# A change to a kernel

A Trainium2 kernel in Tile. Each change is traced through the code before it is run; then its result is given, and at the end why.

## The inputs

From the reference program:

~~~python
D_MODEL = 1024
BATCH = 1
SEQ = 1024
DEPTH = 1
HEAD_DIM = 64
N_ATTN_HEADS = 16
D_ATTN = N_ATTN_HEADS * HEAD_DIM
N_RWKV_HEADS = D_MODEL // HEAD_DIM
D_RWKV = N_RWKV_HEADS * HEAD_DIM
ROPE_DIM = HEAD_DIM // 4
ROPE_THETA = 500000.0
DILATED_GROUPS = ((128, 1), (512, 4), (2048, 16))
BLOCK = 128
DECAY_LORA = 64
ICLR_LORA = 64
GATE_LORA = 128
D_FF = -(-8 * D_MODEL // (3 * 256)) * 256
RMS_EPS = 1e-6
GN_EPS = 64e-5
N_BRANCHES = 2
D_SHIFTED = 3 * D_RWKV + DECAY_LORA + ICLR_LORA + GATE_LORA
D_IN_PROJ = 3 * D_ATTN + D_SHIFTED + N_BRANCHES * D_MODEL
kernel_name = "hybrid_dilated_attn_rwkv7_block"
_drawn_inputs = setup_inputs
def setup_inputs(seed: int = 0) -> dict:
    key = jax.random.key(seed)
    ks = jax.random.split(key, 22)
    f32 = jnp.float32
    L = DEPTH
    def nrm(k, shape, scale):
        return jax.random.normal(k, shape, f32) * scale
    return {
        "x": nrm(ks[0], (BATCH, SEQ, D_MODEL), 1.0),
        "norm_mix_g": 1.0 + nrm(ks[1], (L, D_MODEL), 0.02),
        "w_in": nrm(ks[2], (L, D_MODEL, D_IN_PROJ), D_MODEL ** -0.5),
        "shift_mu": jax.random.uniform(ks[3], (L, D_SHIFTED), f32),
        "decay_w0": jax.random.uniform(ks[4], (L, D_RWKV), f32, -6.0, 1.0),
        "decay_w2": nrm(ks[5], (L, DECAY_LORA, D_RWKV), 0.1 * DECAY_LORA ** -0.5),
        "iclr_a0": nrm(ks[6], (L, D_RWKV), 0.1),
        "iclr_a2": nrm(ks[7], (L, ICLR_LORA, D_RWKV), 0.1 * ICLR_LORA ** -0.5),
        "gate_g2": nrm(ks[8], (L, GATE_LORA, D_RWKV), GATE_LORA ** -0.5),
        "k_k": 0.85 + nrm(ks[9], (L, D_RWKV), 0.02),
        "k_a": 1.0 + nrm(ks[10], (L, D_RWKV), 0.02),
        "r_k": nrm(ks[11], (L, N_RWKV_HEADS, HEAD_DIM), 0.1),
        "ln_x_w": 1.0 + nrm(ks[12], (L, D_RWKV), 0.02),
        "ln_x_b": nrm(ks[13], (L, D_RWKV), 0.02),
        "proj_attn": nrm(ks[14], (L, D_ATTN, D_MODEL), D_ATTN ** -0.5),
        "proj_rwkv": nrm(ks[15], (L, D_RWKV, D_MODEL), D_RWKV ** -0.5),
        "w_out": nrm(ks[16], (L, D_MODEL, D_MODEL), D_MODEL ** -0.5),
        "norm_ffn_g": 1.0 + nrm(ks[17], (L, D_MODEL), 0.02),
        "ffn_w_gate": nrm(ks[18], (L, D_MODEL, D_FF), D_MODEL ** -0.5),
        "ffn_w_up": nrm(ks[19], (L, D_MODEL, D_FF), D_MODEL ** -0.5),
        "ffn_w_down": nrm(ks[20], (L, D_FF, D_MODEL), D_FF ** -0.5),
        "norm_final_g": 1.0 + nrm(ks[21], (D_MODEL,), 0.02),
    }
def setup_inputs(seed=0):
    import zlib
    import numpy as np
    out = dict(_drawn_inputs(seed))
    spreads = {}
    factors = {'norm_mix_g': 4.18,
     'decay_w2': 64.0,
     'iclr_a0': 4.132,
     'iclr_a2': 4.331,
     'k_k': 200.0,
     'k_a': 8.0,
     'ln_x_w': 200.0,
     'ln_x_b': 200.0,
     'norm_ffn_g': 31.512,
     'norm_final_g': 20.729}
    for name, (base, spread) in spreads.items():
        noise = np.random.default_rng([zlib.crc32(name.encode()), seed]).standard_normal(out[name].shape)
        drawn = base * np.exp(spread * noise) if base else spread * noise
        out[name] = __import__('jax').numpy.asarray(drawn.astype(out[name].dtype))
    for name, factor in factors.items():
        out[name] = (out[name] * factor).astype(out[name].dtype)
    return out
~~~

## The kernel

This version passes the check below. Parts that the changes do not touch are left out, as marked.

~~~python
from contextlib import ExitStack
import numpy as np
import concourse.bass as bass
import concourse.tile as tile
from concourse import mybir
from concourse.masks import make_identity
F32 = mybir.dt.float32
F32R = mybir.dt.float32r
BF16 = mybir.dt.bfloat16
AF = mybir.ActivationFunctionType
ALU = mybir.AluOpType
PSUM = bass.MemoryType.PSUM
P = 128
S = 1024
DM = 1024
KT = DM // P
# ... lines 17 to 19 left out
HALF = 512
NF = 2816 // P
L = 64
NCH = HALF // L
# ... lines 24 to 29 left out
S1 = 0.7
SE = 0.6
PB = (4, 4)
GATES = ((0, 1, 2), {1: (3,), 3: (4,), 5: (5,), 7: (6,), 9: (7,), 11: (8,), 13: (9,), 14: (10, 11), 15: (12, 13, 14)}, {7: (15,)})
DECAY = float(np.exp(np.float64(-0.5)))
C_K, C_V, C_SH, C_LORA, C_GLO, C_GA, C_GB = 1024, 2048, 3072, 6144, 6272, 6400, 7424
def host_constants():
    half = 8
    inv = np.float32(500000.0) ** (-np.arange(half, dtype=np.float32) * np.float32(2.0 / 16))
    ang = np.arange(S, dtype=np.float32)[:, None] * inv.astype(np.float32)[None, :]
    cos, sin = np.cos(ang).astype(np.float32).T, np.sin(ang).astype(np.float32).T
    rc = np.ones((P, S), np.float32)
    rs = np.zeros((P, S), np.float32)
# ... lines 43 to 48 left out
    d = 7 * P + np.arange(P)[:, None] - np.arange(S)[None, :]
# ... lines 50 to 70 left out
VECS = [
    ("norm_mix_g", 0, 8), ("shift_mu", 8, 26), ("decay_w0", 34, 8), ("iclr_a0", 42, 8),
    ("k_k", 50, 8), ("k_a", 58, 8), ("r_k", 66, 8), ("ln_x_w", 74, 8), ("ln_x_b", 82, 8),
    ("norm_ffn_g", 90, 8),
# ... lines 75 to 80 left out
def mixed(*jobs):
    live = [[g, (e - s) / n, s + 0.5 * (e - s) / n] for g, n, s, e in jobs]
    while live:
        j = min(live, key=lambda j: j[2])
        j[2] += j[1]
        try:
            next(j[0])
        except StopIteration:
            live.remove(j)
            continue
        yield j[0]
def run(*jobs, first_only=False):
    n = jobs[0][1]
    for g in mixed(*jobs):
        if g is jobs[0][0]:
            n -= 1
            if first_only and n == 0:
                return
class K:
    def __init__(self, ctx, tc, a):
        self.ctx, self.tc, self.nc, self.a = ctx, tc, tc.nc, a
        pool = lambda n, b, **k: ctx.enter_context(tc.tile_pool(name=n, bufs=b, **k))
        self.const = pool("const", 1)
# ... lines 104 to 110 stand in the diff
        for i in range(4):
            nc.sync.dma_start(self.xt[i], a["x"][0, i * P : (i + 1) * P, :])
        self.ident = self.const.tile([P, P], F32, name="ident")
        make_identity(nc, self.ident)
        self.eps = self.const.tile([P, 2], F32, name="eps")
        nc.vector.memset(self.eps[:, 0:1], 1e-6)
        nc.vector.memset(self.eps[:, 1:2], 64e-5)
        self.vec = self.const.tile([P, NV], F32, name="vec")
        self.omu = self.const.tile([P, 26], F32, name="omu")
        self.oka = self.const.tile([P, 8], F32, name="oka")
        nc.scalar.preload_act_table_set("sqrt_and_others")
        for names, eng in ((VECS[:1], nc.sync), (VECS[1:], nc.gpsimd)):
            rows = self.wp.tile([P, P], F32, tag="wraw", name=f"rows{len(names)}", bufs=3)
            nc.vector.memset(rows, 0.0)
            for n, o, c in names:
                src = a[n].rearrange("l (c p) -> (l c) p", p=P) if n != "r_k" else a[n].rearrange(
                    "l (c x) d -> (l c) (x d)", x=2)
                eng.dma_start(rows[o : o + c, :], src)
            pt = self.psg.tile([P, HALF], F32, tag="g", name=f"pvec{len(names)}")
            nc.tensor.transpose(pt[:, :P], rows, self.ident)
            o, e = names[0][1], names[-1][1] + names[-1][2]
            nc.vector.tensor_copy(self.vec[:, o:e], pt[:, o:e])
        self.w_lora = self.weights(a["w_in"][0][:, C_LORA : C_LORA + P], "lora")
# ... lines 134 to 136 left out
        nc.vector.tensor_scalar(out=self.omu, in0=mu, scalar1=-1.0, scalar2=1.0, op0=ALU.mult, op1=ALU.add)
        ka = self.vec[:, V0["k_a"] : V0["k_a"] + 8]
        nc.vector.tensor_scalar(out=self.oka, in0=ka, scalar1=-1.0, scalar2=1.0, op0=ALU.mult, op1=ALU.add)
    def v(self, name, i):
        o = V0[name] + i
        return self.vec[:, o : o + 1]
    def rstd(self, pool, src, name):
        nc = self.nc
        junk = pool.tile([P, DM], F32, tag="nj", name=f"nj_{name}", bufs=1)
        st = pool.tile([P, 2], F32, tag="nst", name=f"nst_{name}", bufs=4)
        nc.scalar.activation(junk, src, AF.Square, accum_out=st[:, 0:1])
        nc.scalar.activation(st[:, 0:1], st[:, 0:1], AF.Sqrt, bias=self.eps[:, 0:1], scale=1.0 / DM)
        nc.vector.reciprocal(out=st[:, 1:2], in_=st[:, 0:1])
        return st[:, 1:2]
    def act(self, name, half):
        return [self.hp.tile([P, KT, HALF], F32R, tag=f"{x}{half}", name=f"{name}{x}{half}") for x in ("hi", "lo")]
    def to_features(self, xs, dst, half, gname, psum):
        nc = self.nc
        hi, lo = dst
        for f in range(KT):
            pt = psum.tile([P, HALF], F32, tag="tr", name=f"trf_{gname}_{half}_{f}")
            for j in range(4):
                nc.tensor.transpose(pt[:, j * P : (j + 1) * P], xs[j][:, f * P : (f + 1) * P], self.ident)
            g = self.v(gname, f)
            nc.scalar.activation(hi[:, f, :], pt, AF.Copy, scale=g)
            nc.vector.scalar_tensor_tensor(out=lo[:, f, :], in0=pt, scalar=g, in1=hi[:, f, :],
                                           op0=ALU.mult, op1=ALU.subtract)
    def weights(self, src, name, lo_eng=None):
        nc = self.nc
        src = src.rearrange("(k p) m -> p k m", p=P)
        out = []
        n = KT // 2
        for i in range(2):
            raw = self.wp.tile([P, n, P], F32, tag="wraw", name=f"wr_{name}_{i}", bufs=3)
            nc.sync.dma_start(raw, src[:, i * n : (i + 1) * n, :])
            whi = self.wp.tile([P, n, P], F32R, tag="whi", name=f"wh_{name}_{i}", bufs=3)
            wlo = self.wp.tile([P, n, P], F32R, tag="wlo", name=f"wl_{name}_{i}", bufs=3)
            nc.scalar.copy(whi, raw)
            (lo_eng or nc.vector).tensor_tensor(out=wlo, in0=raw, in1=whi, op=ALU.subtract)
            out += [(whi[:, k, :], wlo[:, k, :]) for k in range(n)]
        return out
    def gemm(self, w, act, half, name, psum=None):
        g = self.gemm_steps(w, act, half, name, psum)
        while True:
            try:
                next(g)
            except StopIteration as e:
                return e.value
    def gemm_steps(self, w, act, half, name, psum=None):
        nc = self.nc
        hi, lo = act[half]
        pg = (psum or self.psg).tile([P, HALF], F32, tag="g", name=f"pg_{name}_{half}")
        n = 3 * KT
        i = 0
        for k, (whi, wlo) in enumerate(w):
            for lw, rx in ((whi, hi), (whi, lo), (wlo, hi)):
                nc.tensor.matmul(pg, lw, rx[:, k, :], start=(i == 0), stop=(i == n - 1))
                i += 1
            if k % 2 == 1 and k < KT - 1:
                yield
        return pg
    def first_norm(self):
        nc, tc = self.nc, self.tc
        self.h = []
        with tc.tile_pool(name="n0", bufs=1) as pool, tc.tile_pool(name="n0p", bufs=3, space=PSUM) as ps:
            self.setup(pool)
            for half in range(2):
                xs = []
                for j in range(4):
                    i = half * 4 + j
                    xt = self.xt[i]
                    r = self.rstd(pool, xt, f"x{i}")
                    nc.vector.tensor_scalar(out=xt, in0=xt, scalar1=r, scalar2=None, op0=ALU.mult)
                    xs.append(xt)
                self.h.append(self.act("h", half))
                self.to_features(xs, self.h[half], half, "norm_mix_g", ps)
    def attention(self, oa, fill, ob, pb):
        nc, tc, a = self.nc, self.tc, self.a
        with ExitStack() as ctx:
            pool = lambda n, b, **k: ctx.enter_context(tc.tile_pool(name=n, bufs=b, reuse_waits="tile", **k))
# ... lines 217 to 229 left out
            for pr in range(NPAIR):
# ... lines 231 to 234 left out
                else:
                    rest = chain_of([self.gate_gemm(m) for m in fill.get(pr, ())] + [self.proj_rwkv(ob, pb)])
                    run((self.attn_soft(pr, oa), SOFT, 0.0, 0.4), (rest, 80, 0.0, 1.0), first_only=True)
        return rest
    def attn_gemm(self, pr):
        nc, sb, ps, h = self.nc, self.sb, self.ps, self.h
# ... lines 241 to 243 left out
        def put():
            if late:
                u, t = late.pop()
                pt = ps.tile([P, HALF], F32, tag="pt", name=f"ptv{pr}_{u}", bufs=2)
# ... lines 248 to 250 left out
                dst = vt[:, 4 * u : 4 * u + 4]
# ... lines 252 to 255 left out
        for u in range(2):
            pg = yield from self.later(self.gemm_steps(w, h, u, f"v{pr}"), put)
# ... lines 258 to 271 left out
    def attn_qk(self, pr, kind, off):
        nc, sb, h, stk = self.nc, self.sb, self.h, self.stk
        w_in = self.a["w_in"][0]
        w = self.weights(w_in[:, off + pr * P : off + (pr + 1) * P], f"{kind}{pr}", nc.gpsimd)
        for u in range(2):
            nm = f"{kind}{pr}_{u}"
            cs = slice(u * HALF, (u + 1) * HALF)
            pg = yield from self.gemm_steps(w, h, u, nm)
# ... lines 280 to 291 left out
            for hh in range(2):
                A, B = hh * HD, (1 - hh) * HD
                st = sb.tile([P, HALF], F32R, tag=f"st{kind}{hh}", name=f"st_{nm}_{hh}",
# ... lines 295 to 307 left out
        nc, sb, ps, nbias, stk = self.nc, self.sb, self.ps, self.nbias, self.stk
        nm = f"{pr}_{g}_{hh}"
# ... lines 310 to 339 left out
        nc, sb, ps = self.nc, self.sb, self.ps
        nm = f"{pr}_{g}_{hh}"
# ... lines 342 to 352 left out
                pt = ps.tile([P, HALF], F32, tag="pt", name=f"pt{nm}_{kb}", bufs=2)
# ... lines 354 to 366 left out
        A = hh * HD
# ... lines 368 to 397 left out
        nc, a, h, sb = self.nc, self.a, self.h, self.rb
# ... lines 399 to 407 left out
        for i, A in enumerate(R):
# ... lines 409 to 414 left out
        for dst, nm, c0, i, tag in ((la, "lora", C_LORA, 24, "rk"), (gl, "glo", C_GLO, 25, "tt")):
# ... lines 416 to 443 left out
                    pg = self.rp.tile([P, HALF], F32, tag=("pm", "lv", "pm", "st")[n % 4], name=f"pl{kind}{pr}_{u}",
                                      bufs=2 - n % 2)
# ... lines 446 to 455 left out
    def rwkv(self, sd, ad, gd, ob, first, fill):
        nc, tc, a = self.nc, self.tc, self.a
        with ExitStack() as ctx:
            pool = lambda n, b, **k: ctx.enter_context(tc.tile_pool(name=n, bufs=b, reuse_waits="tile", **k))
# ... lines 460 to 502 left out
        nc, a, sb = self.nc, self.a, self.rb
        h = self.h
        for kind in kinds:
# ... lines 506 to 516 left out
        c0 = C_GA + m * P
# ... lines 518 to 525 left out
        nc, sb = self.nc, self.rb
        hi = sb.tile([P, HALF], F32R, tag="hsh", name=f"hsh_{nm}", bufs=1)
        lo = sb.tile([P, HALF], F32R, tag="hsl", name=f"hsl_{nm}", bufs=1)
        nc.scalar.copy(hi, src)
        nc.vector.tensor_tensor(out=lo, in0=src, in1=hi, op=ALU.subtract)
        pss = self.rp.tile([P, HALF], F32, tag="st", name=f"pm{nm}", bufs=1)
        nc.tensor.matmul(pss, self.bones, hi, start=True, stop=False)
        nc.tensor.matmul(pss, self.bones, lo, start=False, stop=True)
        return pss
    def rsqrt(self, x, nm):
        nc, sb = self.nc, self.rb
# ... lines 537 to 539 left out
        nc.scalar.activation(y, y, AF.Exp, scale=-0.5)
# ... lines 541 to 543 left out
    def rwkv_feat(self, n, dd):
        nc, sb, ps = self.nc, self.rb, self.rp
        V, A_, T_ = nc.vector, nc.scalar, nc.tensor
        pr, u = n // 2, n % 2
        nm = f"{pr}_{u}"
        ms, cs = slice(pr * P, (pr + 1) * P), slice(u * HALF, (u + 1) * HALF)
        f = lambda tag, bufs=1, shape=None: sb.tile(shape or [P, HALF], F32, tag=tag, name=f"{tag}_{nm}", bufs=bufs)
        pm = lambda n, shape=None: ps.tile(shape or [P, HALF], F32, tag="pm", name=f"pm{n}_{nm}", bufs=2)
# ... lines 552 to 555 left out
        TT, STT, TS = V.tensor_tensor, V.scalar_tensor_tensor, V.tensor_scalar
        sd, ad = dd
        sg, at = f("sg"), f("at", 2)
        nc.sync.dma_start(sg, sd[ms, cs])
        nc.sync.dma_start(at, ad[ms, cs])
        V.tensor_tensor_scan(sg, self.reset, sg, 0.0, op0=ALU.mult, op1=ALU.add)
        pt = f("pt", 3, [P, NCH, L + 1])
# ... lines 563 to 565 left out
        A_.activation(pi, sg, AF.Exp, scale=DECAY)
# ... lines 567 to 569 left out
        A_.activation(sq, k, AF.Square, scale=col("k_k"))
# ... lines 571 to 577 left out
        A_.activation(ka, at, AF.Identity, scale=col("k_a"), bias=self.oka[:, pr : pr + 1])
        TT(out=k, in0=k, in1=ka, op=ALU.mult)
        TT(out=at, in0=at, in1=kk, op=ALU.mult)
        self.feat[n] = (pt, pi, kk, at)
        yield
    def rwkv_pre(self, n):
        nc, sb, ps = self.nc, self.rb, self.rp
        V, A_, T_ = nc.vector, nc.scalar, nc.tensor
        pr, u = n // 2, n % 2
        nm = f"{pr}_{u}"
        ms, cs = slice(pr * P, (pr + 1) * P), slice(u * HALF, (u + 1) * HALF)
        f = lambda tag, bufs=1, shape=None: sb.tile(shape or [P, HALF], F32, tag=tag, name=f"{tag}_{nm}", bufs=bufs)
        pm = lambda n, shape=None: ps.tile(shape or [P, HALF], F32, tag="pm", name=f"pm{n}_{nm}", bufs=2)
# ... lines 591 to 594 left out
        TT, STT, TS = V.tensor_tensor, V.scalar_tensor_tensor, V.tensor_scalar
        lv = lambda n, shape: ps.tile(shape, F32, tag="lv", name=f"lv{n}_{nm}", bufs=1)
        r, k = (self.xm[x, pr, u] for x in "rk")
        pt, pi, kk, at = self.feat[n]
        ab = f("ab", 2, [P, NCH, 2, 2, L])
        bk = f("bk", 1, [P, NCH, 2, L])
        for hh, A, _ in heads:
# ... lines 602 to 623 left out
        for hh, A, _ in heads:
# ... lines 625 to 640 left out
        for par, src in ((0, H0), (1, H1)):
# ... lines 642 to 653 left out
        pb = self.head_sums(rk, f"bonus_{nm}")
        TT(out=rk, in0=pb, in1=v, op=ALU.mult)
# ... lines 656 to 667 left out
        td, tdt = f("td", 1, [P, NCH, 4, 16]), f("tdt", 1, [P, NCH, 4, 16])
        for i, (dst, eng) in enumerate(((td, nc.gpsimd), (tdt, nc.vector))):
# ... lines 670 to 673 left out
        td, tdt = (t.rearrange("p c b j -> p c (b j)") for t in (td, tdt))
# ... lines 675 to 700 left out
        TT(out=tt, in0=pw, in1=tdt, op=ALU.add)
# ... lines 702 to 718 left out
    def rwkv_chain(self, n, gd, ob):
        nc, sb, ps = self.nc, self.rb, self.rp
        V, A_, T_ = nc.vector, nc.scalar, nc.tensor
        pr, u = n // 2, n % 2
        nm = f"{pr}_{u}"
        ms, cs = slice(pr * P, (pr + 1) * P), slice(u * HALF, (u + 1) * HALF)
        f = lambda tag, bufs=1, shape=None: sb.tile(shape or [P, HALF], F32, tag=tag, name=f"{tag}_{nm}", bufs=bufs)
        pm = lambda n, shape=None: ps.tile(shape or [P, HALF], F32, tag="pm", name=f"pm{n}_{nm}", bufs=2)
# ... lines 727 to 729 left out
        TT, STT, TS = V.tensor_tensor, V.scalar_tensor_tensor, V.tensor_scalar
        ab, aab, tt, sv, uv, bkt, rk, pt = (self.unit[n][x] for x in "ab aab tt sv uv bkt rk pt".split())
        gt = f("gg")
        nc.sync.dma_start(gt, gd[ms, cs])
        py = ps.tile([P, HALF], F32, tag="py", name=f"py_{nm}", bufs=1)
        cp = lambda n: ps.tile([P, HALF], F32, tag="ch", name=f"ch{n}_{nm}", bufs=1)
        for c in range(NCH):
# ... lines 737 to 742 left out
            pu = cp(f"u{c}")
# ... lines 744 to 748 left out
            if not (u == 1 and c == NCH - 1):
                nsv, ncx = (sv, c + 1) if c < NCH - 1 else (self.svs[n + 1], 0)
                s2 = f("s2", 1, [P, L])
                for hh, A, _ in heads:
                    A_.activation(s2[A], sv[A, c, hh, :], AF.Copy, scale=pt[A, c, L : L + 1])
                pd = cp(f"d{c}")
                for hh, A, _ in heads:
                    T_.matmul(pd[A, 0:L], bkt[:, c, A], uv[:, c, hh, :], start=True, stop=True)
                for hh, A, _ in heads:
                    STT(out=nsv[A, ncx, hh, :], in0=pd[A, 0:L], scalar=pt[A, c, L : L + 1], in1=s2[A],
                        op0=ALU.mult, op1=ALU.add)
            for hh, A, _ in heads:
                y = py[A, c * L : c * L + L]
                T_.matmul(y, sv[:, c, hh, :], ab[:, c, hh, 1, :], start=True, stop=False)
                T_.matmul(y, uv[A, c, hh, :], aab[A, c, 1, :], start=False, stop=True)
            yield
        sq = f("sy")
        A_.activation(sq, py, AF.Square)
        pvr = self.head_sums(sq, f"var_{nm}")
        A_.activation(sq, pvr, AF.Identity, scale=1.0 / HD, bias=self.eps[:, 1:2])
        self.rsqrt(sq, f"var_{nm}")
        TT(out=sq, in0=py, in1=sq, op=ALU.mult)
        A_.activation(sq, sq, AF.Identity, scale=col("ln_x_w"), bias=col("ln_x_b"))
        TT(out=sq, in0=sq, in1=rk, op=ALU.add)
        TT(out=sq, in0=sq, in1=gt, op=ALU.mult)
        nc.sync.dma_start(ob[ms, cs], sq)
    def load_act(self, src, halves, bufs):
        nc = self.nc
        n = 0
        for u, (hi, lo) in enumerate(halves):
            for k in range(KT):
                pool, tag, b = bufs[n % len(bufs)]
                n += 1
                raw = pool.tile([P, HALF], F32, tag=tag, name=f"or{src.tensor.name}{u}_{k}", bufs=b)
                nc.sync.dma_start(raw, src[k * P : (k + 1) * P, u * HALF : (u + 1) * HALF])
                nc.scalar.copy(hi[:, k, :], raw)
                nc.vector.tensor_tensor(out=lo[:, k, :], in0=raw, in1=hi[:, k, :], op=ALU.subtract)
                if k % 2:
                    yield
    def proj_rwkv(self, ob, pb):
        nc = self.nc
        act = [self.act("ob", u) for u in range(2)]
        yield from self.load_act(ob, act, ((self.wp, "wraw", 3), (self.sb, "rt", 2)))
        for m in range(KT):
            ms = slice(m * P, (m + 1) * P)
            w = self.weights(self.a["proj_rwkv"][0][:, ms], f"pb{m}")
            for u in range(2):
                pg = yield from self.gemm_steps(w, act, u, f"pb{m}")
                t = self.wp.tile([P, HALF], F32, tag="sh", name=f"pbt{m}_{u}", bufs=2)
                nc.vector.tensor_copy(t, pg)
                nc.sync.dma_start(pb[ms, u * HALF : (u + 1) * HALF], t)
                yield
    def merge(self, x1, oa, pb, rest):
        nc, tc, a = self.nc, self.tc, self.a
        NQ = 4
        W = DM // NQ
        wq = []
        def w_quarter(pool, q):
            hi, lo = (pool.tile([P, KT, W], F32R, tag=x, name=f"wo{x}{q}") for x in ("woh", "wol"))
            for k in range(0, KT, 2):
                raw = self.wp.tile([P, 2, W], F32, tag="wraw", name=f"wor{q}_{k}", bufs=3)
                src = a["w_out"][0][k * P : (k + 2) * P, q * W : (q + 1) * W]
                nc.sync.dma_start(raw, src.rearrange("(k p) m -> p k m", p=P))
                nc.scalar.copy(hi[:, k : k + 2, :], raw)
                nc.gpsimd.tensor_tensor(out=lo[:, k : k + 2, :], in0=raw, in1=hi[:, k : k + 2, :], op=ALU.subtract)
            wq.append((hi, lo))
        for i in range(8):
            nc.gpsimd.dma_start(x1[:, i, :], a["x"][0, i * P : (i + 1) * P, :])
        pool = lambda n, b, **k: tc.tile_pool(name=n, bufs=b, reuse_waits="tile", **k)
        with pool("woa", 1) as wa, pool("mgq", 2, space=PSUM) as ps:
            with pool("mg", 2) as sb, pool("oa", 1) as op:
                oact = [[op.tile([P, KT, HALF], F32R, name=f"oa{x}{u}") for x in ("hi", "lo")] for u in range(2)]
                for _ in chain_of([self.load_act(oa, oact, [(sb, x, 2) for x in ("sga", "sgb")]), rest]):
                    pass
                macts = [self.act("m", u) for u in range(2)]
                w_pa = lambda m: self.weights(a["proj_attn"][0][:, m * P : (m + 1) * P], f"pa{m}")
                nxt = w_pa(0)
                for m in range(KT):
                    ms = slice(m * P, (m + 1) * P)
                    w = nxt
                    if m < KT - 1:
# ... lines 830 to 832 left out
                    for u in range(2):
                        cs = slice(u * HALF, (u + 1) * HALF)
                        sa, sg = (sb.tile([P, HALF], F32, tag=x, name=f"{x}{m}_{u}") for x in ("sga", "sgb"))
                        t = self.wp.tile([P, HALF], F32, tag="sh", name=f"pbl{m}_{u}", bufs=2)
                        nc.sync.dma_start(t, pb[ms, cs])
                        nc.sync.dma_start(sg, self.gates[DM + m * P : DM + (m + 1) * P, cs])
                        nc.sync.dma_start(sa, self.gates[ms, cs])
                        nc.scalar.activation(sg, sg, AF.Sigmoid)
                        nc.scalar.activation(sa, sa, AF.Sigmoid)
                        nc.gpsimd.tensor_tensor(out=t, in0=t, in1=sg, op=ALU.mult)
                        pg = self.gemm(w, oact, u, f"pa{m}")
                        nc.vector.tensor_tensor(out=sa, in0=pg, in1=sa, op=ALU.mult)
                        nc.vector.tensor_tensor(out=sa, in0=sa, in1=t, op=ALU.add)
                        hi, lo = macts[u]
                        nc.scalar.copy(hi[:, m, :], sa)
                        nc.vector.tensor_tensor(out=lo[:, m, :], in0=sa, in1=hi[:, m, :], op=ALU.subtract)
            with pool("wob", NQ - 1) as wb:
                for q in range(1, NQ):
                    w_quarter(wb, q)
                for q, (whi, wlo) in enumerate(wq):
                    for i in range(8):
                        mhi, mlo = macts[i // 4]
                        ts_ = slice(i % 4 * P, (i % 4 + 1) * P)
                        pt = ps.tile([P, W], F32, tag="wo", name=f"wo{q}_{i}", bufs=3)
                        n = 0
                        for k in range(KT):
                            for lw, rx in ((mhi, whi), (mhi, wlo), (mlo, whi)):
                                nc.tensor.matmul(pt, lw[:, k, ts_], rx[:, k, :], start=(n == 0), stop=(n == 3 * KT - 1))
# ... lines 861 to 872 stand in the diff
                    i = half * 4 + j
# ... lines 874 to 946 stand in the diff
    k.gates = k.dram.tile([2 * DM, S], F32, name="gates")
# ... lines 948 to 956 stand in the diff
def kernel(**inputs):
    import concourse.bacc as bacc
    from concourse.bass_utils import run_bass_kernel_spmd
    nc = bacc.Bacc("TRN2", target_bir_lowering=False, num_devices=1)
    arrays, aps = {}, {}
    for name in _INS:
        arr = np.ascontiguousarray(inputs[name])
        arrays[f"in_{name}_dram"] = arr
        aps[name] = nc.dram_tensor(f"in_{name}_dram", arr.shape, mybir.dt.from_np(arr.dtype), kind="ExternalInput").ap()
    for name, arr in host_constants().items():
        arr = np.ascontiguousarray(arr)
        arrays[f"in_{name}_dram"] = arr
        aps[name] = nc.dram_tensor(f"in_{name}_dram", arr.shape, mybir.dt.from_np(arr.dtype), kind="ExternalInput").ap()
    out = nc.dram_tensor("out_0_dram", (1, S, DM), F32, kind="ExternalOutput").ap()
    with tile.TileContext(nc) as tc, ExitStack() as ctx:
        block(ctx, tc, aps, out)
    r = run_bass_kernel_spmd(nc, [arrays], core_ids=[0])
    return r.results[0]["out_0_dram"]
~~~

## The check

Each version is built for the chip and then run in the instruction-level simulator with its race detector on. The run must end, and the outputs must be finite and agree with the reference within bounds. A version can fail by a data race, a semaphore race, a deadlock, NaN or inf, wrong values, a read of memory that it has not written, or a refusal by the build. The simulator fills memory that was never written with NaN and refuses most reads of bytes that still belong to an earlier tile. Tile gives a tile its slot at its first write; tiles of one tag take their slots in the order in which the code first writes them, while other ready work may be reordered; a deadlock over slots is found when the kernel is built. The race detector takes semaphore waits and drains, with what follows from them, as order. Queue order serves between TensorE's matmuls and transposes, except in the row-tile case below; on another engine it does not order a compute instruction's write after an earlier compute instruction's read, whatever the distance. It also counts as data races, when nothing orders them, two engines on one PSUM bank and 32-partition quadrant, reads included; two matmuls from different row tiles of one tiling mode into one bank and quadrant; and two Pool instructions in which different Q7 cores both read or both write the same 16 partitions, the cores being counted from each operand's start partition. A wait on an engine's compute instruction covers its earlier compute instructions. Most reads of SBUF or PSUM bytes last written under another tensor's name are refused, padding included.

## Change 1, to the kernel above

~~~diff
--- before.py
+++ after.py
@@ -104,7 +104,8 @@
         self.wp = pool("wp", 2)
         self.dram = pool("dram", 1, space=bass.MemoryType.DRAM)
         self.hp = pool("h", 1)
-        self.psg = pool("psg", 2, space=PSUM)
+        self.psg_ctx = ExitStack()
+        self.psg = self.psg_ctx.enter_context(tc.tile_pool(name="psg", bufs=2, space=PSUM, reuse_waits="tile"))
     def setup(self, n0):
         nc, a = self.nc, self.a
         self.xt = [n0.tile([P, DM], F32, tag="xt", name=f"xt{i}", bufs=8) for i in range(8)]
@@ -861,12 +862,13 @@
                                 n += 1
                         dst = x1[:, i, q * W : (q + 1) * W]
                         nc.vector.tensor_tensor(out=dst, in0=pt, in1=dst, op=ALU.add)
-                return self.second_norm(x1)
-    def second_norm(self, x1):
+    def second_norm(self, xp, x1, sp4, s3):
         tc, nc = self.tc, self.nc
+        H = KT // 2
         acts = []
         with tc.tile_pool(name="n2", bufs=1, reuse_waits="tile") as pool, \
                 tc.tile_pool(name="n2p", bufs=3, space=PSUM, reuse_waits="tile") as ps:
+            raws = {}
             for half in range(2):
                 xs = []
                 for j in range(4):
@@ -874,73 +876,294 @@
                     r = self.rstd(pool, x1[:, i, :], f"y{i}")
                     xt = pool.tile([P, DM], F32, tag="xt", name=f"yt{i}", bufs=5)
                     nc.vector.tensor_scalar(out=xt, in0=x1[:, i, :], scalar1=r, scalar2=None, op0=ALU.mult)
+                    nc.gpsimd.dma_start(self.x1d[i * P : (i + 1) * P, :], x1[:, i, :])
                     xs.append(xt)
-                acts.append(self.act("h2", half))
-                self.to_features(xs, acts[half], half, "norm_ffn_g", ps)
-        return acts
-    def ffn(self, h2, x1, out, FC=2):
+                hi, lo = self.act("h2", half)
+                acts.append((hi, lo))
+                for f in (0, 4, 1, 5, 2, 6, 3, 7):
+                    pt = ps.tile([P, HALF], F32, tag="tr", name=f"trf_norm_ffn_g_{half}_{f}")
+                    for j in range(4):
+                        nc.tensor.transpose(pt[:, j * P : (j + 1) * P], xs[j][:, f * P : (f + 1) * P], self.ident)
+                    g = self.v("norm_ffn_g", f)
+                    raw = pool.tile([P, HALF], F32, tag=f"a{half}", name=f"a{half}_{f}", bufs=8 if half == 0 else 4)
+                    nc.vector.tensor_scalar(out=raw, in0=pt, scalar1=g, scalar2=None, op0=ALU.mult)
+                    nc.scalar.activation(hi[:, f, :], pt, AF.Copy, scale=g)
+                    nc.vector.tensor_tensor(out=lo[:, f, :], in0=raw, in1=hi[:, f, :], op=ALU.subtract)
+                    raws[half, f] = raw
+            s12 = xp.tile([P, 2, KT, HALF], F32R, tag="x1", name="s12")
+            for k in range(H):
+                a11, a12, a21, a22 = raws[0, k], raws[0, k + H], raws[1, k], raws[1, k + H]
+                s1, s2 = (pool.tile([P, HALF], F32, tag="ss", name=f"s{x}_{k}", bufs=4) for x in "12")
+                nc.gpsimd.tensor_tensor(out=s1, in0=a21, in1=a22, op=ALU.add)
+                nc.gpsimd.tensor_tensor(out=s2, in0=s1, in1=a11, op=ALU.subtract)
+                self.split(s1, s12[:, 0, k, :], s12[:, 1, k, :])
+                self.split(s2, s12[:, 0, k + H, :], s12[:, 1, k + H, :])
+                nc.gpsimd.tensor_tensor(out=a12, in0=a12, in1=s2, op=ALU.subtract)
+                self.split(a12, sp4[:, 0, k, :], sp4[:, 1, k, :])
+                nc.gpsimd.tensor_tensor(out=s3[:, k, :], in0=a11, in1=a21, op=ALU.subtract)
+        return acts, s12
+    def split(self, src, hi, lo, eng=None):
+        nc = self.nc
+        nc.scalar.copy(hi, src)
+        (eng or nc.vector).tensor_tensor(out=lo, in0=src, in1=hi, op=ALU.subtract)
+    def ffn(self, xp, x1, out):
         nc, tc, a = self.nc, self.tc, self.a
-        with tc.tile_pool(name="ff", bufs=2, reuse_waits="tile") as sb, \
-                tc.tile_pool(name="ffq", bufs=2, space=PSUM, reuse_waits="tile") as ps:
-            gf = sb.tile([P, DM], F32, name="gf", bufs=1)
-            nc.gpsimd.dma_start(gf, a["norm_final_g"].unsqueeze(0).broadcast_to([P, DM]))
-            nch = NF // FC
-            for c in range(nch):
-                fs, wd = [], []
-                for f in range(c * FC, (c + 1) * FC):
-                    fsl = slice(f * P, (f + 1) * P)
-                    eng = nc.gpsimd if f == 0 else nc.vector
-                    wg = self.weights(a["ffn_w_gate"][0][:, fsl], f"fg{f}", eng)
-                    wu = self.weights(a["ffn_w_up"][0][:, fsl], f"fu{f}", eng)
-                    fhi = sb.tile([P, S], F32R, tag="fhi", name=f"fhi{f}", bufs=2 * FC)
-                    flo = sb.tile([P, S], F32R, tag="flo", name=f"flo{f}", bufs=2 * FC)
-                    ts = []
-                    for u in range(2):
-                        pg = self.gemm(wg, h2, u, f"fg{f}")
-                        t = sb.tile([P, HALF], F32, tag="ft", name=f"ft{f}_{u}", bufs=4)
-                        nc.scalar.activation(t, pg, AF.Silu)
-                        ts.append(t)
-                    for u, t in enumerate(ts):
-                        cs = slice(u * HALF, (u + 1) * HALF)
-                        pu = self.gemm(wu, h2, u, f"fu{f}", ps)
-                        nc.vector.tensor_tensor(out=t, in0=pu, in1=t, op=ALU.mult)
-                        nc.scalar.copy(fhi[:, cs], t)
-                        nc.vector.tensor_tensor(out=flo[:, cs], in0=t, in1=fhi[:, cs], op=ALU.subtract)
-                    fs.append((fhi, flo))
-                    raw = sb.tile([P, DM], F32, tag="wdr", name=f"wdr{f}", bufs=2)
-                    nc.sync.dma_start(raw, a["ffn_w_down"][0][fsl, :])
-                    dhi = sb.tile([P, DM], F32R, tag="wdh", name=f"wdh{f}", bufs=FC + 1)
-                    dlo = sb.tile([P, DM], F32R, tag="wdl", name=f"wdl{f}", bufs=FC + 1)
-                    nc.scalar.copy(dhi, raw)
-                    nc.gpsimd.tensor_tensor(out=dlo, in0=raw, in1=dhi, op=ALU.subtract)
-                    wd.append((dhi, dlo))
-                for i in range(8):
-                    ts_ = slice(i * P, (i + 1) * P)
-                    for n in range(2):
-                        ns = slice(n * HALF, (n + 1) * HALF)
-                        pd = ps.tile([P, HALF], F32, tag="d", name=f"pd{c}_{i}_{n}", bufs=4)
-                        q = 0
-                        for (fhi, flo), (dhi, dlo) in zip(fs, wd):
-                            for lw, rx in ((fhi, dhi), (fhi, dlo), (flo, dhi)):
-                                nc.tensor.matmul(pd, lw[:, ts_], rx[:, ns], start=(q == 0), stop=(q == 3 * FC - 1))
-                                q += 1
-                        nc.vector.tensor_tensor(out=x1[:, i, ns], in0=pd, in1=x1[:, i, ns], op=ALU.add)
-                        if c == nch - 1:
-                            if n == 0:
-                                st = sb.tile([P, 3], F32, tag="zst", name=f"zst{i}", bufs=4)
-                            junk = sb.tile([P, HALF], F32, tag="zj", name=f"zj{i}_{n}", bufs=2)
-                            nc.scalar.activation(junk, x1[:, i, ns], AF.Square, accum_out=st[:, n : n + 1])
-                            if n == 0:
-                                nc.vector.tensor_scalar(out=st[:, 0:1], in0=st[:, 0:1], scalar1=1.0 / DM, scalar2=1e-6,
-                                                        op0=ALU.mult, op1=ALU.add)
-                    if c == nch - 1:
-                        nc.scalar.activation(st[:, 1:2], st[:, 1:2], AF.Sqrt, bias=st[:, 0:1], scale=1.0 / DM)
-                        nc.vector.reciprocal(out=st[:, 2:3], in_=st[:, 1:2])
-                        for n in range(2):
-                            ns = slice(n * HALF, (n + 1) * HALF)
-                            nc.vector.scalar_tensor_tensor(out=x1[:, i, ns], in0=x1[:, i, ns], scalar=st[:, 2:3],
-                                                           in1=gf[:, ns], op0=ALU.mult, op1=ALU.mult)
-                            nc.sync.dma_start(out[0, ts_, ns], x1[:, i, ns])
+        V, T_ = nc.vector, nc.tensor
+        TT = V.tensor_tensor
+        NP = NF // 2
+        H = KT // 2
+        fd = [self.dram.tile([7, P, HALF], F32, name=f"fd{j}") for j in range(NP)]
+        td = [self.dram.tile([4, P, HALF], F32, name=f"td{j}") for j in range(NP)]
+        FI = {n: i for i, n in enumerate(("A11", "S2", "A12", "S3", "S1", "A22", "S4"))}
+        pool = lambda n, b, **k: tc.tile_pool(name=n, bufs=b, reuse_waits="tile", **k)
+        with ExitStack() as ctx:
+            hs = ctx.enter_context(pool("hs", 1))
+            sp4 = hs.tile([P, 2, H, HALF], F32R, name="sp4")
+            s3 = hs.tile([P, H, HALF], F32, name="s3")
+            acts, s12 = self.second_norm(xp, x1, sp4, s3)
+            sb = ctx.enter_context(pool("ff", 1))
+            ps = ctx.enter_context(pool("ffq", 6, space=PSUM))
+            ft = lambda tag, nm, bufs: sb.tile([P, HALF], F32, tag=tag, name=nm, bufs=bufs)
+            def finish(j, f):
+                s1, s2, s3, s4 = (ft("fs", f"fs{x}_{j}", 4) for x in "1234")
+                P_ = nc.gpsimd.tensor_tensor
+                P_(out=s1, in0=f["A21"], in1=f["A22"], op=ALU.add)
+                P_(out=s2, in0=s1, in1=f["A11"], op=ALU.subtract)
+                P_(out=s3, in0=f["A11"], in1=f["A21"], op=ALU.subtract)
+                P_(out=s4, in0=f["A12"], in1=s2, op=ALU.subtract)
+                for n, t in (("A11", f["A11"]), ("A22", f["A22"]), ("A12", f["A12"]), ("S1", s1), ("S2", s2), ("S3", s3),
+                             ("S4", s4)):
+                    nc.sync.dma_start(fd[j][FI[n]], t)
+            def down_sums(j):
+                w = sb.tile([P, 2, 2, HALF], F32, tag="wr", name=f"wd{j}", bufs=4)
+                src = a["ffn_w_down"][0][2 * j * P : (2 * j + 2) * P, :]
+                nc.sync.dma_start(w, src.rearrange("(x p) (n m) -> p x n m", p=P, n=2))
+                b11, b12, b21, b22 = w[:, 0, 0], w[:, 0, 1], w[:, 1, 0], w[:, 1, 1]
+                P_ = nc.gpsimd.tensor_tensor
+                P_(out=b11, in0=b12, in1=b11, op=ALU.subtract)
+                P_(out=b12, in0=b22, in1=b12, op=ALU.subtract)
+                P_(out=b22, in0=b22, in1=b11, op=ALU.subtract)
+                P_(out=b21, in0=b21, in1=b22, op=ALU.subtract)
+                nc.sync.dma_start(td[j].rearrange("x p m -> p x m"), w.rearrange("p x n m -> p (x n) m"))
+            def load(j):
+                r = {}
+                for kind, name in (("g", "ffn_w_gate"), ("u", "ffn_w_up")):
+                    t = r[kind] = sb.tile([P, KT, 2, P], F32, tag="wr", name=f"w{kind}{j}", bufs=4)
+                    src = a[name][0][:, 2 * j * P : (2 * j + 2) * P]
+                    nc.sync.dma_start(t.rearrange("p k x m -> p k (x m)"), src.rearrange("(k p) m -> p k m", p=P))
+                return r
+            f = {}
+            for x in range(2):
+                fsl = slice(x * P, (x + 1) * P)
+                wg = self.weights(a["ffn_w_gate"][0][:, fsl], f"fg{x}")
+                wu = self.weights(a["ffn_w_up"][0][:, fsl], f"fu{x}")
+                for u in range(2):
+                    pg = self.gemm(wg, acts, u, f"fg{x}")
+                    t = f[f"A{u + 1}{x + 1}"] = ft("gf", f"gf0_{x}_{u}", 6)
+                    nc.scalar.activation(t, pg, AF.Silu)
+                for u in range(2):
+                    t = f[f"A{u + 1}{x + 1}"]
+                    pu = self.gemm(wu, acts, u, f"fu{x}")
+                    TT(out=t, in0=pu, in1=t, op=ALU.mult)
+                if x == 0:
+                    raw = {1: load(1)}
+            hi, lo = acts[1]
+            for k in range(H):
+                self.split(s3[:, k, :], hi[:, k, :], lo[:, k, :])
+            of = lambda t, ks: (t[0][:, ks, :], t[1][:, ks, :])
+            two = lambda t, ks: (t[:, 0, ks, :], t[:, 1, ks, :])
+            k0, k1 = slice(0, H), slice(H, KT)
+            A = {"A11": of(acts[0], k0), "A12": of(acts[0], k1), "A22": of(acts[1], k1), "S3": of(acts[1], k0),
+                 "S1": two(s12, k0), "S2": two(s12, k1), "S4": two(sp4, k0)}
+            finish(0, f)
+            ORDER = (("A11", "B11", "a"), ("S2", "T2", "b"), ("A12", "B21", "a"), ("S3", "T3", "c"), ("S1", "T1", "d"),
+                     ("A22", "T4", "c"), ("S4", "B22", "d"))
+            steps = [(j, p, kind) for j in range(1, NP) for p in range(7) for kind in "gu"]
+            tsum, ops, banks, res, feats = {}, {}, {}, {}, {}
+            def prep(j, p, kind):
+                if p == 0 and kind == "g":
+                    down_sums(j - 1)
+                    if j == NP - 1:
+                        down_sums(j)
+                if p == 4 and kind == "g" and j + 1 < NP:
+                    raw[j + 1] = load(j + 1)
+                w = raw[j][kind]
+                b11, b12, b21, b22 = w[:, 0:H, 0], w[:, 0:H, 1], w[:, H:KT, 0], w[:, H:KT, 1]
+                nm = f"{kind}{j}"
+                P_ = nc.gpsimd.tensor_tensor
+                if p == 0:
+                    t1, t2 = (self.wp.tile([P, H, P], F32, tag="wraw", name=f"t{x}{nm}", bufs=3) for x in "12")
+                    P_(out=t1, in0=b12, in1=b11, op=ALU.subtract)
+                    P_(out=t2, in0=b22, in1=t1, op=ALU.subtract)
+                    P_(out=b12, in0=b22, in1=b12, op=ALU.subtract)
+                    tsum[nm] = t1, t2
+                t1, t2 = tsum[nm]
+                if p == 3:
+                    P_(out=t2, in0=b21, in1=t2, op=ALU.subtract)
+                src = {"B11": b11, "B21": b21, "B22": b22, "T1": t1, "T2": t2, "T3": b12, "T4": t2}[ORDER[p][1]]
+                hi = self.wp.tile([P, H, P], F32R, tag="whi", name=f"fh{nm}_{p}", bufs=3)
+                lo = self.wp.tile([P, H, P], F32R, tag="wlo", name=f"fl{nm}_{p}", bufs=3)
+                self.split(src, hi, lo)
+                ops[j, p, kind] = hi, lo
+            def products(j, p, kind):
+                an, _, bank = ORDER[p]
+                ahi, alo = A[an]
+                whi, wlo = ops.pop((j, p, kind))
+                first = p in (0, 1, 3, 4)
+                if first:
+                    banks[kind, bank] = ps.tile([P, HALF], F32, tag="m", name=f"m{kind}{bank}{j}")
+                pm = banks[kind, bank]
+                n = 0
+                for k in range(H):
+                    for lw, rx in ((whi, ahi), (whi, alo), (wlo, ahi)):
+                        T_.matmul(pm, lw[:, k, :], rx[:, k, :], start=(first and n == 0), stop=(n == 3 * H - 1),
+                                  skip_group_check=True)
+                        n += 1
+                return pm
+            def evacuate(j, p, kind, pm):
+                r = res
+                nm = f"{kind}{j}"
+                g = kind == "g"
+                new = lambda n: ft("gf", f"{n}{nm}", 6) if g else ft("uu", f"{n}{nm}", 4)
+                P_ = nc.gpsimd.tensor_tensor
+                F = feats.setdefault(j, {})
+                if p == 0:
+                    r[kind, "u2"] = new("u2")
+                    nc.scalar.copy(r[kind, "u2"], pm)
+                elif p == 1:
+                    TT(out=r[kind, "u2"], in0=pm, in1=r[kind, "u2"], op=ALU.add)
+                elif p == 2:
+                    if g:
+                        F["A11"] = new("c11")
+                        nc.scalar.activation(F["A11"], pm, AF.Silu)
+                    else:
+                        TT(out=F["A11"], in0=pm, in1=F["A11"], op=ALU.mult)
+                elif p == 3:
+                    r[kind, "u3"] = new("u3")
+                    TT(out=r[kind, "u3"], in0=pm, in1=r[kind, "u2"], op=ALU.add)
+                else:
+                    dst, add, name = {4: ("u3", "u3", "A22"), 5: ("c21", "u2", "A21"), 6: ("u2", "u2", "A12")}[p]
+                    if p == 5:
+                        r[kind, dst] = new("c21")
+                    t = r[kind, dst]
+                    TT(out=t, in0=pm, in1=r[kind, add], op=ALU.add)
+                    if g:
+                        F[name] = t
+                        nc.scalar.activation(t, t, AF.Silu)
+                    else:
+                        P_(out=F[name], in0=t, in1=F[name], op=ALU.mult)
+                        if p == 6:
+                            finish(j, F)
+            LEAD = 2
+            for s in range(-LEAD, len(steps)):
+                if s + LEAD < len(steps):
+                    prep(*steps[s + LEAD])
+                if s >= 0:
+                    evacuate(*steps[s], products(*steps[s]))
+        self.psg_ctx.close()
+        with ExitStack() as ctx:
+            up = ctx.enter_context(pool("fu", 1))
+            sb = ctx.enter_context(pool("fw", 1))
+            ps = ctx.enter_context(pool("fo", 8, space=PSUM))
+            u2, u3 = (up.tile([P, 4, HALF], F32, name=n) for n in ("du2", "du3"))
+            x1 = xp.tile([P, 8, DM], F32, tag="x1", name="x1b")
+            gf = sb.tile([P, DM], F32, name="gnf", bufs=1)
+            wdn = a["ffn_w_down"][0]
+            PRODS = (("A11", "B11", 0), ("S2", "T2", 1), ("A12", "B21", 0), ("S3", "T3", 1), ("S1", "T1", 0),
+                     ("A22", "T4", 1), ("S4", "B22", 0))
+            TI = {"T1": 0, "T3": 1, "T4": 2, "T2": 3}
+            keep = []
+            def operand(p, j):
+                fn, wn, _ = PRODS[p]
+                fr, wr = (sb.tile([P, HALF], F32, tag="raw", name=f"{x}{p}_{j}", bufs=8) for x in ("fr", "wr"))
+                nc.sync.dma_start(fr, fd[j][FI[fn]])
+                if wn in TI:
+                    src = td[j][TI[wn]]
+                else:
+                    r0, c0 = 2 * j + (wn[1] == "2"), int(wn[2] == "2")
+                    src = wdn[r0 * P : (r0 + 1) * P, c0 * HALF : (c0 + 1) * HALF]
+                nc.sync.dma_start(wr, src)
+                if p == 6 and j < KT:
+                    (fh, fl), (wh, wl) = ((h[:, j, :], l[:, j, :]) for h, l in keep)
+                else:
+                    fh, fl, wh, wl = (sb.tile([P, HALF], F32R, tag=x, name=f"d{x}{p}_{j}", bufs=4)
+                                      for x in ("fh", "fl", "wh", "wl"))
+                self.split(fr, fh, fl)
+                self.split(wr, wh, wl)
+                return fh, fl, wh, wl
+            def mm(pt, o, i, n, first, last):
+                fh, fl, wh, wl = o
+                ts_ = slice(i * P, (i + 1) * P)
+                for x, (lw, rx) in enumerate(((fh, wh), (fh, wl), (fl, wh))):
+                    T_.matmul(pt, lw[:, ts_], rx, start=(first and n == 0 and x == 0),
+                              stop=(last and x == 2), skip_group_check=True)
+            lo_, up_ = slice(0, HALF), slice(HALF, DM)
+            st = {}
+            def square(i, n):
+                if i not in st:
+                    st[i] = sb.tile([P, 4], F32, tag="zst", name=f"zst{i}", bufs=8)
+                junk = sb.tile([P, HALF], F32, tag="zj", name=f"zj{i}_{n}", bufs=2)
+                nc.scalar.activation(junk, x1[:, i, n * HALF : (n + 1) * HALF], AF.Square, accum_out=st[i][:, n : n + 1])
+            def store(i):
+                s = st[i]
+                V.tensor_scalar(out=s[:, 0:1], in0=s[:, 0:1], scalar1=1.0 / DM, scalar2=1e-6, op0=ALU.mult, op1=ALU.add)
+                nc.scalar.activation(s[:, 2:3], s[:, 1:2], AF.Sqrt, bias=s[:, 0:1], scale=1.0 / DM)
+                V.reciprocal(out=s[:, 3:4], in_=s[:, 2:3])
+                for n in range(2):
+                    ns = slice(n * HALF, (n + 1) * HALF)
+                    V.scalar_tensor_tensor(out=x1[:, i, ns], in0=x1[:, i, ns], scalar=s[:, 3:4], in1=gf[:, ns],
+                                           op0=ALU.mult, op1=ALU.mult)
+                    nc.sync.dma_start(out[0, i * P : (i + 1) * P, ns], x1[:, i, ns])
+            def done(p, i, pt):
+                P_ = nc.gpsimd.tensor_tensor
+                if p == 0:
+                    nc.scalar.copy(u2[:, i, :], pt)
+                elif p == 1:
+                    TT(out=u2[:, i, :], in0=pt, in1=u2[:, i, :], op=ALU.add)
+                    for r, c in ((4 + i, lo_), (i, up_)):
+                        P_(out=x1[:, r, c], in0=x1[:, r, c], in1=u2[:, i, :], op=ALU.add)
+                elif p == 2:
+                    TT(out=x1[:, i, lo_], in0=pt, in1=x1[:, i, lo_], op=ALU.add)
+                    square(i, 0)
+                elif p == 3:
+                    TT(out=u3[:, i, :], in0=pt, in1=u2[:, i, :], op=ALU.add)
+                    P_(out=x1[:, 4 + i, up_], in0=x1[:, 4 + i, up_], in1=u3[:, i, :], op=ALU.add)
+                else:
+                    r, c, n = {4: (4 + i, up_, 1), 5: (4 + i, lo_, 0), 6: (i, up_, 1)}[p]
+                    TT(out=x1[:, r, c], in0=pt, in1=x1[:, r, c], op=ALU.add)
+                    square(r, n)
+                    if p > 4:
+                        store(r)
+            banks = {}
+            seq = [(p, j) for p in range(7) for j in range(NP)]
+            LEAD = 2
+            o = {}
+            for s in range(-LEAD, len(seq)):
+                if s + LEAD < len(seq):
+                    p, j = seq[s + LEAD]
+                    if (p, j) == (6, 0):
+                        keep = [self.act("dk", x) for x in range(2)]
+                    o[p, j] = operand(p, j)
+                if s < 0:
+                    continue
+                p, j = seq[s]
+                if (p, j) == (0, 4):
+                    nc.gpsimd.dma_start(x1, self.x1d.rearrange("(i p) m -> p i m", p=P))
+                    nc.gpsimd.dma_start(gf, a["norm_final_g"].unsqueeze(0).broadcast_to([P, DM]))
+                b, first = PRODS[p][2], p in (0, 1, 3, 4)
+                if first and j == 0:
+                    banks[b] = [ps.tile([P, HALF], F32, tag="o", name=f"o{p}_{i}") for i in range(4)]
+                if p < 6:
+                    for i in range(4):
+                        mm(banks[b][i], o[p, j], i, j, first, j == NP - 1)
+                    if j == NP - 1:
+                        for i in range(4):
+                            done(p, i, banks[b][i])
+                elif j == NP - 1:
+                    for i in range(4):
+                        for x in range(NP):
+                            mm(banks[b][i], o[6, x], i, x, False, x == NP - 1)
+                        done(6, i, banks[b][i])
 def block(ctx, tc, a, out):
     k = K(ctx, tc, a)
     d = {n: k.dram.tile([DM, S], F32, name=n) for n in ("oa", "ob", "pb", "sd", "ad", "gd")}
@@ -948,9 +1171,11 @@
     k.first_norm()
     k.rwkv(d["sd"], d["ad"], d["gd"], d["ob"], *GATES[:2])
     rest = k.attention(d["oa"], GATES[2], d["ob"], d["pb"])
-    x1 = ctx.enter_context(tc.tile_pool(name="x1", bufs=1, reuse_waits="tile")).tile([P, 8, DM], F32, name="x1")
-    h2 = k.merge(x1, d["oa"], d["pb"], rest)
-    k.ffn(h2, x1, out)
+    k.x1d = k.dram.tile([S, DM], F32, name="x1d")
+    xp = ctx.enter_context(tc.tile_pool(name="x1", bufs=1, reuse_waits="tile"))
+    x1 = xp.tile([P, 8, DM], F32, tag="x1", name="x1")
+    k.merge(x1, d["oa"], d["pb"], rest)
+    k.ffn(xp, x1, out)
 _INS = ["x", "norm_mix_g", "w_in", "shift_mu", "decay_w0", "decay_w2", "iclr_a0", "iclr_a2", "gate_g2", "k_k", "k_a",
         "r_k", "ln_x_w", "ln_x_b", "proj_attn", "proj_rwkv", "w_out", "norm_ffn_g", "ffn_w_gate", "ffn_w_up",
         "ffn_w_down", "norm_final_g"]
~~~

### Trace

1. Hunks in order.
 - `psg` becomes a pool of its own `ExitStack` with `reuse_waits="tile"`, tag `g`, 2 banks.
 - `merge` loses its call of `second_norm`.
 - `second_norm(xp, x1, sp4, s3)` stores `x1` to DRAM `x1d`, keeps raw features (`a0` 8 slots, `a1` 4), and builds `s12` (tag `x1`, 1 slot), `sp4` and `s3`.
 - `split` is new.
 - `ffn` is replaced. Its first part is a seven-product gate/up loop with tags `wr` 4, `wraw` 3, `whi`/`wlo` 3, `gf` 6, `uu` 4, `fs` 4 and PSUM `m` 6. Its second part is the down projection with PSUM `o` 8.
 - `block` makes `x1d`, the pool `xp`, and calls `ffn(xp, x1, out)`.

2. Is the seven-product algebra right? With `t1 = b12 - b11`, `t2 = b22 - t1`, `T3 = b22 - b12`, and at p=3 `t2 = b21 - t2`, T4 has the sign that lets it be added. Bank a holds A11·B11, then adds A12·B21, which is C11. `u2` is P1 + S2·T2. Bank c holds S3·T3 plus A22·T4, and with `u2` gives C21. Bank d holds S1·T1, which with `u3` gives C22; adding S4·B22 and `u2` gives C12. The tuples `{4: ("u3", "u3", "A22"), 5: ("c21", "u2", "A21"), 6: ("u2", "u2", "A12")}` match. In `down_sums` the in-place order gives T1, T3, T4, T2 at indices 0, 1, 2, 3, and `TI` says the same. The values close.

3. Are the PSUM accumulations sound? `start=(first and n == 0)` holds on p = 0, 1, 3, 4 only; p = 2, 5, 6 continue in the bank of the earlier product. Each tile is [128, 512] fp32, a whole bank, so the Trainium skill's PSUM rule (a first matmul clears the bits of its whole bank) hurts no other tile, and an engine's read leaves the bits set. Banks: `psg` 2 + `n2p` 3, later `psg` 2 + `ffq` 6 = 8, then `fo` 8 after `self.psg_ctx.close()`. Live `m` tiles peak at about four for c and d over g and u, with 6 slots. This closes.

4. Does `x1` lose its data to `s12`? Both have tag `x1` in a pool of one slot. The last reads of `x1` are the norm's ops and `nc.gpsimd.dma_start(self.x1d[...], x1[:, i, :])`; `s12` is first written after them, in another tile of the tag, so it waits for their end. `x1b` is filled whole from `x1d` by the DMA at `(0, 4)`, before `done(0, ...)`. This closes.

5. Space in the gate/up part, bytes per partition: `h` 65536, `x1` 32768, `wp` 3·2048·3 + 2·2080 = 22592, `hs` 16384 + 8192 = 24576, `ff` 8192 + 12288 + 32768 + 8192 = 61440. Sum 206912. The printed constants add about 1120, giving about 208032 against about 208 KiB. Some constants stand in lines left out, so the exact total cannot be formed; the printed lines do not exceed the limit.

6. Tag `wr`, 4 slots. First writes: `wg1`, `wu1`, `wd0`, `wg2`, `wu2`, `wd1`. `load(2)` comes at the prep of (1, 4, g). `wd0` is freed by its store to `td[0]`, so a fifth tile finds a slot without needing a later `wr` tile. At j = 10 the live tiles are `wg10`, `wu10`, `wd9`, `wd10`, which is four. This closes.

7. Tags `whi`/`wlo`, 3 slots, with `LEAD = 2`. When `prep(*steps[s + 2])` runs, steps s, s+1 and s+2 hold one tile each, three in all, and `products(s)` frees one. The count closes, but the order of these tiles matters in the next step.

8. Tag `wraw`, 3 slots. For each of `gj` and `uj` at p == 0: `t1, t2 = (self.wp.tile([P, H, P], F32, tag="wraw", name=f"t{x}{nm}", bufs=3) for x in "12")`, kept by `tsum[nm] = t1, t2`. How long do they live? `t1` is read at p = 0 (for `t2`) and again at p = 4, where `ORDER[4]` is `("S1", "T1", "d")`. `t2` is read at p = 1, rewritten at p = 3, and read at p = 5. Steps go (1,0,g), (1,0,u), (1,1,g), (1,1,u), and on to (1,4,g).

9. Counted by hand for j = 1, with the earlier `wraw` tiles of `weights` released:
 - (1,0,g): t1g1 takes slot 0, t2g1 slot 1.
 - (1,0,u): t1u1 takes slot 2. t2u1 needs a fourth slot.
 The first of the three to end is t1g1, last read by `self.split(src, hi, lo)` in prep (1,4,g); t2g1 ends at (1,5,g) and t1u1 at (1,4,u). So the first write of t2u1, `P_(out=t2, in0=b22, in1=t1, op=ALU.subtract)`, waits for the split of (1,4,g).

10. Can the scheduler run the split of (1,4,g) ahead? Its copy first writes `fhg1_4`, of tag `whi`. Tiles of one tag are first written in code order, so `fhu1_1` must come before it. `fhu1_1` is the copy of T2, `src = t2u1` at (1,1,u), which needs the write of t2u1. The cycle is: t2u1 write → release of t1g1 → split of (1,4,g) → `fhg1_4` after `fhu1_1` → read of t2u1 → t2u1 write. Reordering other work does not break it. The in-place T3 in `b12` and T4 in `t2` save tiles, but four still stand at once.

11. Could a slot come from elsewhere? Every printed `wraw` call says `bufs=3` (or `("wraw", 3)` through `load_act`), and none asks for 4. t1g1 cannot be released early, because its release depends on all its accessors, the p = 4 read among them.

12. Remaining places, briefly. `raw` in the down part: two per operand, 8 slots, each split at once, so no hold. `fh`/`fl`/`wh`/`wl`, 4 slots, with at most three operands open; for p = 6 the first eight live in `keep` (tags `hi0`…`lo1`, whose `acts` have ended) and j = 8, 9, 10 take three slots. `o`: the four tiles of p = 3 take banks whose tiles ended at p = 2 or p = 1. `zst`: 8 slots for 8 rows. GpSimd operands are all in SBUF. These close.

13. Weighing: algebra, PSUM and `x1` reuse hold. The fault met is the `wraw` count: four live tiles in three slots, already at j = 1, with the release behind tiles that themselves need the fourth. It does not depend on timing and would be met while the kernel is built. The forecast is a deadlock over slots.

Verdict before the run: it deadlocks (chance of passing: 6 in 100).

### Result

The version deadlocked.

~~~text
DeadlockException: Deadlock detected!
Tile x1b_22595 (needed by I-22733, InstDMACopy from kernel.py::1151) is waiting for a slot of tag 'x1' of pool 'x1' (bufs=1); all of that tag's slots are held by s12_19263.
Tile wd1_19861 (needed by I-19862, InstDMACopy from kernel.py::940) is waiting for a slot of tag 'wr' of pool 'ff' (bufs=4); all of that tag's slots are held by wg1_19450, wg2_19743, wu1_19452, wu2_19745.
Tile t2u1_19624 (needed by I-19626, InstTensorTensor from kernel.py::997) is waiting for a slot of tag 'wraw' of pool 'wp' (bufs=3); all of that tag's slots are held by t1g1_19614, t1u1_19623, t2g1_19615.
If the tiles on a line above must be live at the same time, raise bufs= for their tag or give some of them another tag.
  line 1196, in kernel: with tile.TileContext(nc) as tc, ExitStack() as ctx:
~~~

## Trying a fix

Step 9 found this fault. The `wraw` line of the message names its three holders, `t1g1`, `t1u1` and `t2g1`, and its waiter, `t2u1`; the `wr` and `x1` lines are queued behind it. A repair must supply a fourth slot, and `sh` has two idle ones.

~~~diff
--- before.py
+++ after.py
@@ -993,5 +993,6 @@
                 P_ = nc.gpsimd.tensor_tensor
                 if p == 0:
-                    t1, t2 = (self.wp.tile([P, H, P], F32, tag="wraw", name=f"t{x}{nm}", bufs=3) for x in "12")
+                    t1 = self.wp.tile([P, H, P], F32, tag="wraw", name=f"t1{nm}", bufs=3)
+                    t2 = self.wp.tile([P, H, P], F32, tag="sh", name=f"t2{nm}", bufs=2)
                     P_(out=t1, in0=b12, in1=b11, op=ALU.subtract)
                     P_(out=t2, in0=b22, in1=t1, op=ALU.subtract)
~~~

Two `t1` tiles now share three `wraw` slots, and two `t2` tiles fill the two `sh` slots until p = 5, before the next j asks for them. A `t2` tile has the 2048 bytes per partition of the printed `sh` tiles, so no space is added. The `wr` and `x1` waits should then end through earlier reads. The remaining risk is a fault in the down projection that the deadlock hid. Chance of passing: 82 in 100.

The patched version passed the check.

The run confirms that the mix of `wraw` and `sh` builds and passes, so the `wr` and `x1` waits were no shortages of their own; the patched version was not run on a chip. The patch cures the fault and gives up no part of the change. That the two `sh` slots are idle here rests on printed lines, which use the tag in `proj_rwkv` and `merge`. The try says that a repair must supply a fourth slot. That is too strict: a repair that ended the use of one of the three holders before the first write of `t2u1` could serve as well.

## Why change 1 failed

The rule that decides the case is the check's: tiles of one tag are first written in code order, so a slot must come free without any read that stands behind the waiting tile. Before the change, `weights`, `load_act` and `w_quarter` read each `wraw` tile right after its load, by one copy and one subtraction, and nothing kept it for later steps.

On a chip. The build stops while the instructions are being ordered, so no program exists and nothing reaches a chip.

The trace in hindsight. The cause was reached: steps 8 to 10 name the tile, the three holders and the cycle, and the result bears them out. Of the deciding steps, 6, 8, 9 and 10 hold. Step 6's tag `wr` appears in the message as a stall, not as a separate shortage, since the patched version changes no `wr` line and passes. Step 5 rested on constants in left-out lines; the patched version draws on `sh`, which `wp` already counts there.

To carry over. When a loop keeps temporaries in a shared tag across several later steps, count all those live at once over every interleaved kind, and check whether the read that frees one stands behind a tile that needs the missing slot.
